# A change to a kernel

A Trainium2 kernel in raw Bass. Each change is traced through the code before it is run; then its result is given, and at the end why.

## The inputs

From the reference program:

~~~python
D_MODEL = 1024
BATCH = 1
SEQ = 256
DEPTH = 2
N_MIXERS = 2
EPS = 1e-6
LRU_WIDTH = 1280
LRU_BLOCKS = 10
LRU_BLOCK_W = LRU_WIDTH // LRU_BLOCKS
LRU_CONV = 4
LRU_C = 8.0
N_HEADS = 16
HEAD_DIM = 64
N_KV = 4
GROUP = N_HEADS // N_KV
N_BRANCH = 3
CMP_BLOCK = 32
CMP_STRIDE = 16
CMP_HIDDEN = 256
SEL_BLOCK = 64
N_SELECT = 8
WINDOW = 512
Q_BLOCK = 64
FORCED_BONUS = 1e4
NEG = -1e30
Q_COLS = N_HEADS * HEAD_DIM
KV_COLS = 2 * N_KV * HEAD_DIM
NSA_IN = Q_COLS + N_BRANCH * KV_COLS + N_BRANCH * N_HEADS
D_FF = 3072
FFN_CONV = 3
GRID_W = 64
CTX_LEN = 256
CONV_W = 512
CONV_K = 31
NA_HEADS = 8
NA_W = NA_HEADS * HEAD_DIM
NA_KH_MAX = 8
NA_KW = 16
NA_QCW = 16
NA_KCW = 32
NA_NCB = GRID_W // NA_QCW
GQA_Q_HEADS = 8
GQA_KV_HEADS = 2
GQA_Q_W = GQA_Q_HEADS * HEAD_DIM
GQA_KV_W = GQA_KV_HEADS * HEAD_DIM
Q_BLOCK_2 = 128
FFN_HIDDEN = ((8 * D_MODEL + 767) // 768) * 256
ROPE_THETA = 10000.0
NEG_2 = -1e30
IN_WIDTH = sum(IN_SPLITS)
_drawn_inputs = setup_inputs
def setup_inputs(seed=0):
    out = dict(first_inputs(seed))
    for name, value in second_inputs(seed + 1).items():
        if name != "x":
            out[name + "_2"] = value
    return out
def setup_inputs(seed=0):
    import zlib
    import numpy as np
    out = dict(_drawn_inputs(seed))
    spreads = {}
    factors = {'lru_gate_b': 3.116,
     'nsa_cmp_b1': 8.0,
     'ffn_conv_b': 3.666,
     'b_mod_2': 4.288,
     'norm1_g_2': 6.2,
     'norm2_g_2': 2.696,
     'conv_b_2': 8.0,
     'conv_ln_g_2': 6.082,
     'conv_ln_b_2': 8.0,
     'na_rpb_2': 8.0,
     'q_norm_g_2': 8.0,
     'k_norm_g_2': 8.0}
    for name, (base, spread) in spreads.items():
        noise = np.random.default_rng([zlib.crc32(name.encode()), seed]).standard_normal(out[name].shape)
        drawn = base * np.exp(spread * noise) if base else spread * noise
        out[name] = __import__('jax').numpy.asarray(drawn.astype(out[name].dtype))
    for name, factor in factors.items():
        out[name] = (out[name] * factor).astype(out[name].dtype)
    return out
~~~

## The kernel

This version passes the check below. Parts that the changes do not touch are left out, as marked.

~~~python
import numpy as np
import concourse.bass as bass
from concourse import mybir
from contextlib import ExitStack
F32 = mybir.dt.float32
F32R = mybir.dt.float32r
ALU = mybir.AluOpType
ACT = mybir.ActivationFunctionType
AX = mybir.AxisListType.X
P = 128
D = 1024
KD = D // P
S = 256
S2 = 2 * S
# ... lines 15 to 21 left out
HEADS = 16
DH = 64
# ... lines 24 to 29 left out
CW = 512
KC = CW // P
# ... lines 32 to 37 left out
TILES = 32
HALF = TILES // 2
SLOTS = 4
JOB = 8
SPLITS = 4
AHEAD = SPLITS - 1
BODIES = 2
# ... lines 45 to 52 left out
    return where
PARAM = columns([
    ("lru_g", KD), ("nsa_g", KD), ("ffn_g", 2 * KD), ("final_g", KD), ("norm1", 2 * KD), ("norm2", 2 * KD),
    ("final2", KD), ("lru_cw", KL * CONV_L), ("lru_cb", KL), ("gate_b", 2 * KL), ("a_param", KL),
    ("ffn_cw", 2 * KF1 * CONV_F), ("ffn_cb", 2 * KF1), ("cmp_b1", 4), ("cmp_pos", 2 * HALF),
    ("b_mod", 2 * 48), ("conv_w", 2 * KC * CONV_K), ("conv_b", 2 * KC), ("ln_g", 2 * KC), ("ln_b", 2 * KC),
# ... lines 59 to 65 stand in the diff
MOD_V = 3
STREAM = [("lru_in", 160, SPLIT), ("lru_gate", 20, DIRECT), ("mod0", TILES * (12 - MOD_V), DIRECT), ("lru_out", 80, DIRECT),
          ("ffn_in0", 384, SPLIT), ("ffn_out0", 192, SPLIT), ("nsa_q", 64, SPLIT), ("nsa_kv", 64, SPLIT),
          ("nsa_v", 32, SPLIT), ("nsa_gate", 8, SPLIT), ("mod0v", 32, VECTOR), ("cmp", 32, DIRECT), ("mod0v", 32, VECTOR), ("cmp", 32, DIRECT),
# ... lines 70 to 76 stand in the diff
        else:
            STREAM += [(f"gates{_l}{_b}", 64, SPLIT)]
        STREAM += [(f"branch{_l}{_b}", 32, DIRECT)]
    STREAM += [(f"out{_l}", 64, SPLIT), (f"mlp_in{_l}a", TILES * HALF_A, SPLIT), (f"mlp_out{_l}a", 16 * HALF_A, SPLIT),
               (f"mlp_in{_l}b", TILES * HALF_B, SPLIT), (f"mlp_out{_l}b", 16 * HALF_B, SPLIT)]
STAGE_HALVES, FIRST_JOB = {}, {}
# ... lines 83 to 100 left out
FIRST_HALF = {n: v[0] for n, v in STAGE_HALVES.items()}
LAST_JOB = {v: j for j, (v, _) in enumerate(JOBS)}
PLACE = {v: HALF_KIND[:v].count(HALF_KIND[v]) for v in range(HALVES)}
DOTS = 8
BANKS = [("lru_in", (5, 5, 5, 5)), ("lru_gate", (3, 3, 2, 2)), ("mod0", (0, 0, 0, 12 - MOD_V)), ("lru_out", (2,) * 4),
         ("ffn_in0", (12,) * 4), ("ffn_out0", (2,) * 4), ("nsa_q", (2,) * 4), ("nsa_kv", (2,) * 4),
# ... lines 107 to 114 stand in the diff
              (f"mlp_in{_l}b", (HALF_B,) * 4), (f"mlp_out{_l}b", (2,) * 4)]
USED, _c = {}, [0, 0, 0, 0]
for _name, _uses in BANKS:
    USED[_name] = list(_c)
    _c = [a + b for a, b in zip(_c, _uses)]
HIDDEN, _c = {}, 0
# ... lines 121 to 123 left out
class Count:
    def __init__(self, base=0):
        self.base, self.k, self.per, self.n = base, 0, 0, None
    def next(self, k=1):
        if self.n is None:
            self.base += k
            return self.base
        self.k += k
        return self.n * self.per + (self.base + self.k)
    def enter(self, per):
        self.per = per
# ... lines 135 to 141 left out
    for c, per in counts:
# ... lines 143 to 161 left out
def attention_jobs(layer=None):
    if layer is None:
        return [("nsa", t, p, q) for t in range(HEADS // 2) for q in range(2) for p in range(2)]
    tiles = (0, 2) if layer == 0 else (0,)
    return [(kind, t, p, q0 + q) for kind in ("gqa", "na") for t in range(4) for q0 in tiles for q in range(2) for p in range(2)]
# ... lines 167 to 182 left out
def used_pair(v, kind, q):
    n = len(key_blocks(kind, q)) * P
    return v.rearrange("p h (b k) -> p (h b) k", b=2)[:, :, 0:n] if kind == "nsa" else v[:, :, 0:n]
def program(nc, wstream, params_in, consts_in, rpb_in, c_in, x_in, out):
    ctx = ExitStack()
    with ctx:
        def sb(name, shape, kind=F32):
            return ctx.enter_context(nc.sbuf_tensor(name, shape, kind))
        def sem(name):
            return ctx.enter_context(nc.semaphore(name))
# ... lines 193 to 201 left out
        eps = sb("eps", [P, 1])
        rs = sb("rs", [P, S2])
        small = sb("small", [P, 320])
# ... lines 205 to 212 left out
        def part(at, *shape):
            n = int(np.prod(shape))
            assert at + n <= ARENA, at + n
            a = arena[:, at:at + n]
            if len(shape) == 2:
                a = a.rearrange("p (a b) -> p a b", b=shape[1])
            if len(shape) == 3:
                a = a.rearrange("p (a b c) -> p a b c", b=shape[1], c=shape[2])
            return a
        def par(name, i=0, n=1):
            return prm[:, PARAM[name] + i:PARAM[name] + i + n]
        def con(name, i, n):
            return cst[:, CONST[name] + i:CONST[name] + i + n]
        ident, rope = (con(n, 0, P) for n in ("ident", "rope"))
# ... lines 227 to 249 left out
        a_rpb = part(2304, 8 * 6, GRID)
        a_y = part(0, KD, S2)
        a_cy = part(5376, KC, S2)
        a_nak, a_nav, a_naq = (part(7424 + 2048 * i, 4, S2) for i in range(3))
        a_sig = part(7424, KD, S2)
        a_c = (part(4096, D), part(15616, D))
# ... lines 256 to 261 stand in the diff
        sq = part(17152, 4, S2)
        scaled = part(17152, 8, S)
        s_cm = small[:, 0:16]
        s_cs = small[:, 16:32]
        s_cr = small[:, 32:48]
        s_max = small[:, 48:56]
# ... lines 268 to 278 stand in the diff
        raw_used = sem("raw_used")
        weights_rounded, weights_ready, weights_used = (sem(n) for n in ("weights_rounded", "weights_ready", "weights_used"))
        pool_written = sem("pool_written")
        params_landed, x_landed, rpb_landed, ctx_landed = sem("params_landed"), sem("x_landed"), sem("rpb_landed"), sem("ctx_landed")
        acc_full = [sem(f"acc_full{b}") for b in range(4)]
        acc_free = [sem(f"acc_free{b}") for b in range(4)]
        squares_ready, sums_ready, root_ready = (sem(n) for n in ("squares_ready", "sums_ready", "root_ready"))
        h_rounded = sem("h_rounded")
        scaled_ready, h_ready = sem("scaled_ready"), sem("h_ready")
        act_tile_ready = sem("act_tile_ready")
        dve_tile_ready = sem("dve_tile_ready")
        silu_ready, mod_turned, mod_taken = sem("silu_ready"), sem("mod_turned"), sem("mod_taken")
        pe_aux_full, pe_aux_free = sem("pe_aux_full"), sem("pe_aux_free")
        operand_ready = sem("operand_ready")
        act_operand_ready = sem("act_operand_ready")
        score_full, score_max, prob_exp, prob_ready = (sem(n) for n in ("score_full", "score_max", "prob_exp", "prob_ready"))
        turned_full, turned_ready, o_full, o_free = (sem(n) for n in ("turned_full", "turned_ready", "o_full", "o_free"))
        dve_step, act_step, pool_step = sem("dve_step"), sem("act_step"), sem("pool_step")
# ... lines 297 to 302 stand in the diff
        rotated, centred = sem("rotated"), sem("centred")
        out_ready, out_stored = sem("out_ready"), sem("out_stored")
        block = ctx.enter_context(nc.Block())
        def split_jobs(one):
            def ahead(stage, g, turn=0):
                job = FIRST_JOB[stage] + g
                per = BODIES * TILES // JOB
                if isinstance(turn, int):
                    job, turn = job + per * turn, 0
                    if job + AHEAD > RUN_LAST[job]:
                        return
                one(job + AHEAD, turn)
# ... lines 315 to 322 left out
        def _(sp):
            sp.dma_start(x[:, :, 0:S], x_in[:, :, 0:S]).then_inc(x_landed, 16)
            def load(v, slot, tiles):
                src = wstream[v:v + 1, :, 0:tiles * P] if isinstance(v, int) else wstream[bass.ds(v, 1), :, 0:tiles * P]
                sp.dma_start(ring[:, slot, 0:tiles * P], src.rearrange("u p n -> (u p) n")).then_inc(landed[slot], 16)
            def free(v, turn):
                o = v - SLOTS
                if HALF_KIND[o] == SPLIT:
                    sp.wait_ge(weights_ready, turn * (SLOTS * HALF // JOB) + (LAST_JOB[o] + 1))
                elif HALF_KIND[o] == DIRECT:
                    sp.wait_ge(raw_used, turn * SLOTS + (PLACE[o] + 1))
                else:
                    sp.wait_ge(mod_summed, turn * SLOTS * DOTS + (PLACE[o] + 1) * DOTS)
# ... lines 336 to 396 left out
        def _(pe):
            state = {"release": None, "closing": None}
            squares, hr, taken = Count(), Count(), Count()
            oper, aoper = Count(), Count()
            jobs_done = Count()
            def mm(*a, **k):
                ins = nc.tensor.matmul(*a, **k)
                if state["release"]:
                    ins.then_inc(state["release"], 1)
                state["release"], state["closing"] = state["closing"], None
                return ins
            def raw(stage, turn=0):
                def tile(t, n=1):
                    half = STAGE_HALVES[stage][t // HALF]
                    if t % HALF == 0:
                        pe.wait_ge(landed[half % SLOTS], turn * 16 + 16 * (half // SLOTS + 1))
# ... lines 413 to 417 left out
            def job(stage, g, n=0):
                j = FIRST_JOB[stage] + g
                pe.wait_ge(weights_ready, n * 4 + (j + 1))
                def tile(t, count=1):
                    return [v[:, j % SPLITS, t * P:(t + count) * P] for v in (w_hi, w_lo)]
                return tile
# ... lines 424 to 432 left out
            def free(stage, b, n):
                pe.wait_ge(acc_free[b], n + USED[stage][b])
            def norm(N):
                for k in range(KD):
                    pe.wait_ge(squares_ready, squares.next())
                    ins = nc.tensor.matmul(psO[:, 0:N], ones[:], sq[:, k % 4, 0:N], start=k == 0, stop=k == KD - 1)
                    if k:
                        ins.then_inc(sums_ready, 1)
# ... lines 441 to 449 stand in the diff
                            pe.wait_ge(h_ready, hr.next(first))
                        ins = product(acc[m][:, 0:N], w(k), h_(k, 0, N), k == 0, k == KD - 1)
                    ins.then_inc(acc_full[m], 1)
# ... lines 453 to 464 stand in the diff
                            free(banks, first_bank + q, 0)
                        left, right = h_(k, q * P, (q + 1) * P), w(k % per * max(width // P, 1), max(width // P, 1))
                        ins = product(acc[first_bank + q][:, 0:width], left, [r[:, 0:width] for r in right], k == 0, k == KD - 1)
                        if k == KD - 1:
                            ins.then_inc(acc_full[first_bank + q], 1)
                job_done()
# ... lines 471 to 490 left out
            def modulation(l):
# ... lines 492 to 495 left out
                for n, j, i in steps(pe, 12 - MOD_V, (taken, 1)):
# ... lines 497 to 501 left out
                    pe.wait_ge(acc_free[3], n + (USED[stage][3] + 1))
                    pe.wait_ge(mod_taken, taken.next())
# ... lines 504 to 506 left out
            def softmax(layer=None):
                jobs = attention_jobs(layer)
                pairs = len(jobs) // 2
                base = jobs_done.base
                for v in range(pairs + 3):
                    if v < pairs:
# ... lines 513 to 516 left out
                        for p in range(2):
                            rows_ = slice(DH * p, DH * p + DH)
                            bank = score_pairs[v % 2][:, p, :]
# ... lines 520 to 529 left out
                    if v >= 4 and v % 2 == 0:
# ... lines 531 to 554 left out
                        for n in range(last + 1):
                            for p in range(2):
                                val, pr, first = terms[p][n]
# ... lines 558 to 601 left out
            for kv in range(2):
                pe.wait_ge(operand_ready, oper.next())
# ... lines 604 to 608 left out
            for m in range(2):
                pe.wait_ge(acc_free[m], USED["cmp"][m] + 1)
# ... lines 611 to 615 left out
            pe.wait_ge(operand_ready, oper.next())
# ... lines 617 to 621 left out
            pe.wait_ge(acc_free[0], USED["cmp2"][0] + 1)
            pe.wait_ge(acc_free[1], USED["cmp2"][1] + 1)
# ... lines 624 to 631 left out
            pe.wait_ge(operand_ready, oper.next(2))
# ... lines 633 to 637 left out
            softmax()
            pe.wait_ge(o_free, jobs_done.base // 4)
            hidden_out("nsa_out", KD, n_q, S, lambda k: None)
            ffn(1)
            def dual(l):
                N = S2 if l == 0 else S
# ... lines 644 to 660 stand in the diff
                        q = 2 * m + e
                        for k in range(KD):
# ... lines 663 to 691 stand in the diff
                    def between(m):
                        if (n, m) == (0, 3):
                            pe.wait_ge(conv_done, KC * (l + 1))
                            for c in range(KC):
                                ins = mm(psT[:, 0:N], ones[:], a_cy[:, c, 0:N], start=c == 0, stop=c == KC - 1)
                            ins.then_inc(pe_aux_full, 1)
                        if (n, m) == (1, 1):
                            for c in range(KC):
                                pe.wait_ge(act_operand_ready, aoper.next())
# ... lines 701 to 703 left out
                for br in range(3):
                    src = (a_naq, a_gq, a_cy)[br]
# ... lines 706 to 708 left out
                    if br == 2:
                        pe.wait_ge(act_operand_ready, aoper.next(KC))
# ... lines 711 to 715 left out
                hidden_out(f"out{l}", KD, [h_hi, h_lo], N, lambda k: pe.wait_ge(h_ready, hr.next()))
                norm(N)
                for p, units in (("a", HALF_A), ("b", HALF_B)):
                    for n, j, i in steps(pe, units, peel=int(p == "a")):
                        first = p == "a" and isinstance(n, int) and n == 0
# ... lines 721 to 727 left out
        def _(act):
            tiles, scaled_c, jobs_done, sums = Count(), Count(), Count(), Count()
            cen = Count()
            def full(stage, b, n):
                act.wait_ge(acc_full[b], n + (USED[stage][b] + 1))
            def freed(stage, b, n):
                act.wait_ge(acc_free[b], n + (USED[stage][b] + 1))
            def go(o, i, f, **k):
                return nc.scalar.activation(o, i, f, **k)
            def root_of(N, bank, width, summed, rows=P):
                act.wait_ge(*summed)
                go(rs[0:rows, 0:N], bank[0:rows, 0:N], ACT.Sqrt, scale=1.0 / width, bias=eps[0:rows, :]).then_inc(root_ready, 1)
# ... lines 740 to 768 left out
            def after(stage):
                return lambda k: freed(stage, k % 4, k // 4)
            def copy(stage, b, n, o, i, func=ACT.Copy, **k):
                full(stage, b, n)
                go(o, i, func, **k).then_inc(acc_free[b], 1)
# ... lines 774 to 796 left out
            for n in range(KL):
                go(l_b[:, n, :], l_r[:, n, :], ACT.Exp, scale=sca[:, 20 + n:21 + n])
                go(l_t[:, n, :], l_r[:, n, :], ACT.Tanh, scale=sca[:, 30 + n:31 + n]).then_inc(act_tile_ready, 1)
                if n % 3 == 2:
                    mod_row(0, n // 3)
            for n in range(KL):
                act.wait_ge(dve_tile_ready, tiles.next())
                go(l_t[:, n, :], l_t[:, n, :], ACT.Sqrt, scale=2.0).then_inc(act_tile_ready, 1)
                if n < 9 - MOD_V:
                    mod_row(0, 3 + n)
            def ffn(l, before):
# ... lines 808 to 810 left out
                for n, j, i in steps(act, 12):
                    ahead(st, 4 * j, i)
                    for e in range(2):
                        ahead(st, 4 * j + 1 + e, i)
                        freed(st, e, n)
                        act.wait_ge(acc_free[2 + e], n + USED[st][2 + e])
                        go(f_gelu[:, e, :], f_conv[:, e, :], ACT.Gelu_apprx_tanh).then_inc(act_tile_ready, 1)
# ... lines 818 to 820 left out
            def softmax(layer=None):
                jobs = attention_jobs(layer)
                pairs = len(jobs) // 2
                base = jobs_done.base
                for v in range(pairs + 4):
                    if 2 <= v < pairs + 2:
# ... lines 827 to 832 left out
                        go(used_pair(pT[:, (2 * u) % 4:(2 * u) % 4 + 2, :], kind, q), used_pair(turn_pair, kind, q), ACT.Copy).then_inc(turned_ready, 1)
                    if v < pairs:
                        kind, t, _, q = jobs[2 * v]
                        act.wait_ge(score_max, base // 2 + v + 1)
                        for p in range(2):
                            j = 2 * v + p
# ... lines 839 to 845 stand in the diff
                        kind, t, _, q = jobs[n]
                        out_ = (base + n) // 4
                        act.wait_ge(o_full, out_ + 1)
                        o = {"nsa": n_q, "na": a_naq, "gqa": a_gq}[kind]
                        go(o[:, t, q * P:(q + 2) * P], out_banks[out_ % 2][:, 0:S], ACT.Copy).then_inc(o_free, 1)
# ... lines 851 to 853 left out
            for s in range(2):
                go(n_c[s], n_c[s], ACT.Silu).then_inc(c_ready, 1)
# ... lines 856 to 875 left out
            for q in range(2):
                act.wait_ge(dve_tile_ready, tiles.next())
                go(s_p[:, q, 0:HEADS * NCMP], s_p[:, q, 0:HEADS * NCMP], ACT.Exp).then_inc(act_tile_ready, 1)
# ... lines 879 to 883 left out
            def dual(l):
                N = S2 if l == 0 else S
                if l == 0:
                    act.wait_ge(ctx_landed, 16)
                    dual_norm(S2, lambda k: act.wait_ge(first_done, k + 1), l, 0)
                else:
                    dual_norm(S2, after("mlp_out0b"), l, 0)
                for n in range(2):
                    for m in range(4):
                        ahead(f"in{l}", 4 * n + m)
                        if m >= 2:
                            e = m - 2
                            act.wait_ge(acc_free[e], USED[f"conv_in{l}"][e] + n)
# ... lines 897 to 927 stand in the diff
                        for m in range(4):
                            ahead(f"gates{l}{br}", 4 * n + m)
                            copy(f"gates{l}{br}", m, n, a_sig[:, 4 * n + m, 0:N], acc[m][:, 0:N], func=ACT.Sigmoid)
                            if (l, br, n, m) == (0, 0, 0, 0):
                                act.wait_ge(c_landed, 64)
                                for s in range(2):
                                    go(a_c[s], a_c[s], ACT.Silu).then_inc(c_ready, 1)
                            if (br, n, m) == (0, 1, 0):
                                for c in range(KC):
                                    act.wait_ge(centred, cen.next())
                                    go(s_p[:, c, 0:N], a_cy[:, c, 0:N], ACT.Square).then_inc(act_operand_ready, 1)
                            if (br, n, m) == (0, 1, 1):
                                root_of(N, psO, CW, (ln_summed, l + 1))
                    if br == 0:
                        for c in range(KC):
                            act.wait_ge(centred, cen.next())
                            go(a_cy[:, c, 0:N], a_cy[:, c, 0:N], ACT.Silu, scale=par("ln_g", l * KC + c),
                               bias=par("ln_b", l * KC + c)).then_inc(act_operand_ready, 1)
                    start_run(f"gates{l}{br + 1}" if br < 2 else f"out{l}")
                for m in range(KD):
                    freed(f"branch{l}2", m % 4, m // 4)
                    go(h_hi[:, m, 0:N], a_y[:, m, 0:N], ACT.Copy).then_inc(h_rounded, 1)
# ... lines 950 to 952 left out
                for p, units in (("a", HALF_A), ("b", HALF_B)):
                    st = f"mlp_in{l}{p}"
                    for n, j, i in steps(act, units):
                        for e in range(2):
                            ahead(st, 4 * j + e, i)
                            act.wait_ge(acc_free[2 + e], n + USED[st][2 + e])
# ... lines 959 to 967 left out
        def _(dve):
            V = nc.vector
            step, roots, at, sums, aux, turn_c, jobs_done, rounded, hn = (Count() for _ in range(9))
            def link(ins):
                ins.then_inc(dve_step, 1)
                dve.wait_ge(dve_step, step.next())
            def full(stage, b, n):
                dve.wait_ge(acc_full[b], n + (USED[stage][b] + 1))
# ... lines 976 to 983 left out
            def h_norm(N, gain, bias=None):
                inverse(N)
                tiles = [(k, s) for k in range(KD) for s in range(N // S)]
# ... lines 987 to 1051 left out
            link(V.tensor_scalar(par("q_g", 0, 2), par("q_g", 0, 2), DH ** -0.5, None, ALU.mult))
# ... lines 1053 to 1105 left out
            def ffn(l):
# ... lines 1107 to 1110 left out
                for n, j, i in steps(dve, 12, (step, 2 * CONV_F - 2), (at, 2)):
                    for e in range(2):
# ... lines 1113 to 1117 left out
                        for d in range(1, CONV_F):
# ... lines 1119 to 1122 left out
                            else:
                                ins.then_inc(acc_free[e], 1)
                    for e in range(2):
                        ahead(st, 4 * j + 2 + e, i)
                        full(st, 2 + e, n)
                        dve.wait_ge(act_tile_ready, at.next())
                        product(f"ffn{l}", n, e, f_prod[:, e, :], f_gelu[:, e, :], acc[2 + e][:, 0:S])
                residual(f"ffn_out{l}", KF1)
            def softmax(layer=None):
                jobs = attention_jobs(layer)
                pairs = len(jobs) // 2
                base = jobs_done.base
                for v in range(pairs + 1):
                    if v < pairs:
# ... lines 1137 to 1147 left out
                            link(ins)
                        if kind == "na" and q < 2:
                            for p in range(2):
                                head = 2 * t + p
                                bias = a_rpb[:, head * 6 + 2 - 2 * q:head * 6 + 6 - 2 * q, :].rearrange("p a b -> p (a b)")
                                sc = score_pairs[v % 2][:, p, 0:S]
# ... lines 1154 to 1161 stand in the diff
                        dve.wait_ge(prob_exp, base + 2 * v)
                        r_ = s_rec[:, i:i + 4] if kind == "nsa" else s_rec[:, i:i + 4:2]
                        link(V.reciprocal(r_, s_sum[:, i:i + 4] if kind == "nsa" else s_sum[:, i:i + 4:2]))
                        if kind == "nsa":
                            g = n_gate[:, q, HEADS:3 * HEADS].rearrange("p (b h) -> p h b", b=2)[:, head_of(kind, t, 0):head_of(kind, t, 1) + 1:GROUP, :]
                            r2 = r_.rearrange("p (h b) -> p h b", b=2)
# ... lines 1168 to 1183 left out
            for m in range(4):
# ... lines 1185 to 1190 left out
                ins.then_inc(acc_free[m], 1)
            for kv in range(2):
                dve.wait_ge(acc_free[2 * kv + 1], USED["nsa_kv"][2 * kv + 1] + 1)
# ... lines 1194 to 1199 left out
                ins.then_inc(operand_ready, 1)
# ... lines 1201 to 1249 left out
            def dual_residual(stage, l, gate, N, chunks):
                for m in range(KD):
# ... lines 1252 to 1257 left out
                    ins.then_inc(acc_free[m % 4], 1)
            def dual_norm(N, which, l):
                h_norm(N, lambda k, s: gn[:, which, s, k:k + 1], lambda k, s: mods[:, l, 24 * which + k, s:s + 1])
            def dual(l):
# ... lines 1262 to 1270 left out
                for n in range(2):
                    ahead(f"in{l}", 4 * n)
                    ahead(f"in{l}", 4 * n + 1)
                    for e in range(2):
                        ahead(f"in{l}", 4 * n + 2 + e)
                        full(f"conv_in{l}", e, n)
                        dve.wait_ge(acc_free[2 + e], USED[f"conv_in{l}"][2 + e] + n + 1)
                        V.tensor_tensor(a_u3[:, 2 * n + e, 0:ns, HALO:HALO + S], acc[e][:, 0:N].rearrange("p (s t) -> p s t", t=S),
                                        s_p[:, e, 0:N].rearrange("p (s t) -> p s t", t=S), ALU.mult).then_inc(acc_free[e], 1)
                for e in range(2):
                    dve.wait_ge(acc_free[e], USED[f"conv_in{l}"][e] + 2)
                cy = a_cy.rearrange("p c (s t) -> p c s t", t=S)
                def conv(c, j):
                    w = prm[:, bass.ds(j + (PARAM["conv_w"] + (l * KC + c) * CONV_K), 1)]
                    return V.scalar_tensor_tensor(out=cy[:, c, 0:ns, :], in0=a_u3[:, c, 0:ns, bass.ds(j, S)], scalar=w, in1=cy[:, c, 0:ns, :],
                                                  op0=ALU.mult, op1=ALU.add)
                for c in range(KC):
                    V.tensor_scalar(cy[:, c, 0:ns, :], a_u3[:, c, 0:ns, 0:S], par("conv_w", (l * KC + c) * CONV_K), par("conv_b", l * KC + c),
                                    ALU.mult, ALU.add).then_inc(dve_step, 1)
                def tap(j):
                    for c in range(KC):
# ... lines 1292 to 1300 stand in the diff
                step.base += (CONV_K - 1) * KC
# ... lines 1302 to 1327 stand in the diff
                    for g in range(8):
                        ahead(f"gates{l}{br}", g)
                        if (br, g) == (0, 4):
                            dve.wait_ge(pe_aux_full, aux.next())
                            link(V.tensor_scalar(rs[:, 0:N], psT[:, 0:N], 1.0 / CW, None, ALU.mult))
                            for c in range(KC):
                                V.tensor_tensor(a_cy[:, c, 0:N], a_cy[:, c, 0:N], rs[:, 0:N], ALU.subtract).then_inc(centred, 1)
                        if (br, g) == (0, 5):
                            inverse(N)
                            for c in range(KC):
                                V.tensor_tensor(a_cy[:, c, 0:N], a_cy[:, c, 0:N], rs[:, 0:N], ALU.mult).then_inc(centred, 1)
# ... lines 1339 to 1342 left out
                    for m in range(KD + 2 * (br == 2)):
# ... lines 1344 to 1347 left out
                        if br == 2 and m >= 2:
                            dve.wait_ge(h_rounded, rounded.next())
# ... lines 1350 to 1353 left out
                        if m < 4:
                            dve.wait_ge(acc_free[m], USED[f"gates{l}{br}"][m] + 2)
                        o, g, a = a_y[:, m, 0:N], a_sig[:, m, 0:N], acc[m % 4][:, 0:N]
                        if br == 0:
                            V.tensor_tensor(o, a, g, ALU.mult).then_inc(acc_free[m % 4], 1)
                        else:
                            link(V.tensor_tensor(s_p[:, m % 2, 0:N], a, g, ALU.mult))
                            V.tensor_tensor(o, o, s_p[:, m % 2, 0:N], ALU.add).then_inc(acc_free[m % 4], 1)
# ... lines 1362 to 1366 left out
                for p, units in (("a", HALF_A), ("b", HALF_B)):
                    st = f"mlp_in{l}{p}"
                    for n, j, i in steps(dve, units):
                        ahead(st, 4 * j, i)
                        ahead(st, 4 * j + 1, i)
                        for e in range(2):
                            ahead(st, 4 * j + 2 + e, i)
                            full(st, 2 + e, n)
                            dve.wait_ge(acc_free[e], n + (USED[st][e] + 1))
# ... lines 1376 to 1379 left out
            norm(S, lambda k: par("final2", k), f_out, out_ready)
def constants():
    c = np.zeros((P, CONST["end"]), np.float32)
    def put(name, a):
        a = a.reshape(P, -1)
# ... lines 1385 to 1391 stand in the diff
            r[i + 16, i] = -1.0
        else:
            r[i - 16, i] = 1.0
    put("rope", r)
    half = DH // 2
    freqs = np.power(np.float32(10000.0), -np.arange(0, half, 2, dtype=np.float32) / half).astype(np.float32)
# ... lines 1398 to 1407 left out
    end, centre = start + CMP_BLOCK - 1, start + (CMP_BLOCK - 1) / 2.0
# ... lines 1409 to 1418 left out
def tiles_of(w):
    k, m = w.shape
    return w.reshape(k // P, P, m // P, P).transpose(2, 0, 1, 3).reshape(-1, P, P)
def rows_of(w):
    k, m = w.shape
    return w.reshape(k // P, P, m // P, P).transpose(0, 2, 1, 3).reshape(-1, P, P)
def pairs(w, half, width=2 * P):
    return [tiles_of(np.concatenate([w[:, i:i + width], w[:, half + i:half + i + width]], axis=1)) for i in range(0, half, width)]
def weight_stream(a):
    out = np.zeros((HALVES, P, HALF, P), np.float32)
    tiles = {name: sum(s[1] for s in STREAM if s[0] == name) for name in STAGE_HALVES}
    def put(name, *parts):
        t = 0
        for part in parts:
            for tile in part:
                out[STAGE_HALVES[name][t // HALF], :, t % HALF, :] = tile
                t += 1
        assert tiles[name] == t, (name, t)
# ... lines 1437 to 1439 left out
    first = 12 - MOD_V
# ... lines 1441 to 1447 left out
    order = [head_of("nsa", t, p) for t in range(HEADS // 2) for p in range(2)]
# ... lines 1449 to 1452 left out
    g = np.zeros((D, P), np.float32)
    g[:, 0:48] = w[:, D + 1536:]
    put("nsa_gate", rows_of(g))
    put("cmp", *[tiles_of(a["nsa_cmp_w1"][0, i]) for i in range(2)])
    put("nsa_out", tiles_of(a["nsa_w_out"][0].reshape(HEADS, DH, D)[order].reshape(D, D)))
    order = [head_of("gqa", t, p) for t in range(4) for p in range(2)]
# ... lines 1459 to 1467 stand in the diff
            put(f"branch{l}{b}", tiles_of(rows))
        put(f"out{l}", tiles_of(a["w_out_2"][l]))
        w = pairs(a["w_ffn_in_2"][l], FF2)
        put(f"mlp_in{l}a", *w[:HALF_A])
        put(f"mlp_in{l}b", *w[HALF_A:])
        put(f"mlp_out{l}a", tiles_of(a["w_ffn_out_2"][l][:HALF_A * 2 * P]))
# ... lines 1474 to 1477 left out
    def put(name, v):
        v = v.reshape(P, -1)
        out[:, PARAM[name]:PARAM[name] + v.shape[1]] = v
# ... lines 1481 to 1495 left out
        put(name, np.concatenate([a[key].T, a[key].T], axis=0))
# ... lines 1497 to 1501 left out
def position_biases(rpb):
    r, qc = np.arange(P) // GRID, np.arange(P) % GRID
    rows = 4 + np.arange(6)[None, :] + (1 - r)[:, None]
# ... lines 1505 to 1525 left out
~~~

## The check

Each version is built for the chip and then run in the instruction-level simulator with its race detector on. The run must end, and the outputs must be finite and agree with the reference within bounds. A version can fail by a data race, a semaphore race, a deadlock, NaN or inf, wrong values, a read of memory that it has not written, or a refusal by the build. The simulator fills memory that was never written with NaN and refuses most reads of bytes that still belong to an earlier tile. The race detector takes semaphore waits and drains, with what follows from them, as order. Queue order serves between TensorE's matmuls and transposes, except in the row-tile case below; on another engine it does not order a compute instruction's write after an earlier compute instruction's read, whatever the distance. It also counts as data races, when nothing orders them, two engines on one PSUM bank and 32-partition quadrant, reads included; two matmuls from different row tiles of one tiling mode into one bank and quadrant; and two Pool instructions in which different Q7 cores both read or both write the same 16 partitions, the cores being counted from each operand's start partition. A wait on an engine's compute instruction covers its earlier compute instructions. Most reads of SBUF or PSUM bytes last written under another tensor's name are refused, padding included.

## Change 1, to the kernel above

~~~diff
--- before.py
+++ after.py
@@ -59,7 +59,7 @@
     ("q_g", 2), ("k_g", 2), ("c", 2 * KD), ("w2k", 2 * P), ("w2v", 2 * DH),
 ])
 CONST = columns([
-    ("ident", P), ("head_sel", 18), ("rope", P), ("cos", S), ("sin", S), ("causal", 2 * S),
+    ("ident", P), ("head_sel", 2), ("rope", P), ("cos", S), ("sin", S), ("causal", 2 * S),
     ("cmp_bias", 2 * HEADS * NCMP), ("cmp_mask", 2 * NCMP), ("na_mask", GRID),
 ])
 SPLIT, DIRECT, VECTOR = "split", "direct", "vector"
@@ -70,7 +70,7 @@
           ("mod0v", TILES * MOD_V - 64, VECTOR), ("nsa_out", 64, DIRECT),
           ("ffn_in1", 384, SPLIT), ("ffn_out1", 192, SPLIT)]
 for _l in range(DEPTH):
-    STREAM += [(f"in{_l}", 192, SPLIT), (f"in_gkv{_l}", 16, SPLIT)]
+    STREAM += [(f"in{_l}", 208, SPLIT)]
     for _b in range(3):
         if _l == 0:
             STREAM += [(f"gates{_l}{_b}", 32, SPLIT), ("mod1", 32, VECTOR), (f"gates{_l}{_b}", 32, SPLIT), ("mod1", 96, VECTOR)]
@@ -107,8 +107,8 @@
          ("nsa_v", (1, 1, 0, 0)), ("nsa_gate", (0, 0, 1, 1)), ("cmp", (1,) * 4),
          ("cmp2", (1, 1, 0, 0)), ("nsa_out", (2,) * 4), ("ffn_in1", (12,) * 4), ("ffn_out1", (2,) * 4)]
 for _l in range(DEPTH):
-    BANKS += [(f"conv_in{_l}", (2,) * 4), (f"naq{_l}", (1,) * 4), (f"nak{_l}", (1,) * 4), (f"nav{_l}", (1,) * 4),
-              (f"gq{_l}", (1,) * 4), (f"gkv{_l}", (1, 0, 1, 1))]
+    BANKS += [(f"conv_in{_l}", (2,) * 4), (f"gq{_l}", (1,) * 4), (f"gkv{_l}", (1, 0, 1, 1)),
+              (f"naq{_l}", (1,) * 4), (f"nak{_l}", (1,) * 4), (f"nav{_l}", (1,) * 4)]
     for _b in range(3):
         BANKS += [(f"gates{_l}{_b}", (2,) * 4), (f"branch{_l}{_b}", (2,) * 4)]
     BANKS += [(f"out{_l}", (2,) * 4), (f"mlp_in{_l}a", (HALF_A,) * 4), (f"mlp_out{_l}a", (2,) * 4),
@@ -256,6 +256,7 @@
         a_gq = part(13568, 4, S2)
         a_gk = part(15616, S2)
         a_gv = part(16640, 4, P)
+        k_sq = part(16128, S2)
         s_p = part(17152, 4, S2)
         n_pT = part(14112, 4, S2)
         a_pT = part(0, 4, S2)
@@ -268,11 +269,12 @@
         s_sum = small[:, 56:64]
         s_rec = small[:, 64:72]
         sca = small[:, 92:132]
+        head_root = small[:, 148:188]
         silc = small[:, 132:148].rearrange("p (k s) -> p k s", s=2)
         banks = ctx.enter_context(nc.psum_tensor("ps", [P, 8, 512], F32))
         ps = [banks[:, i, :] for i in range(8)]
         acc, psS, psT, psO = ps[0:4], ps[4:6], ps[6], ps[7]
-        head_rows, head_factors, head_turns = ps[4], (ps[5], ps[6]), (ps[7], ps[4])
+        head_turns, head_sums, key_factor = (ps[4], ps[5]), ps[6], ps[7]
         score_pairs, turn_pair, out_banks = (banks[:, 4:6, :], banks[:, 2:4, :]), banks[:, 6:8, :], (ps[0], ps[1])
         cmp_banks = (psS, (psT, psO))
         landed = [sem(f"landed{s}") for s in range(SLOTS)]
@@ -297,6 +299,7 @@
         c_landed, c_ready, mod_summed = sem("c_landed"), sem("c_ready"), sem("mod_summed")
         rpb_ready, rpb_place = sem("rpb_ready"), sem("rpb_place")
         head_summed, head_spread, head_turned = sem("head_summed"), sem("head_spread"), sem("head_turned")
+        rope_step = sem("rope_step")
         ones_ready, consts_landed = sem("ones_ready"), sem("consts_landed")
         conv_done, ln_summed = sem("conv_done"), sem("ln_summed")
         decay_ready, pads_ready, first_done = sem("decay_ready"), sem("pads_ready"), sem("first_done")
@@ -441,9 +444,9 @@
                     elif state["release"]:
                         ins.then_inc(state["release"], 1)
                         state["release"] = None
-            def gemm_group(banks, stage, u, n, N=S, first=0, between=None):
+            def gemm_group(banks, stage, u, n, N=S, first=0, between=None, first_job=None):
                 for m in range(4):
-                    w = job(stage, m, u)
+                    w = job(stage, m, u) if first_job is None else job(stage, first_job + m)
                     free(banks, m, n)
                     for k in range(KD):
                         if first and m == 0:
@@ -453,12 +456,14 @@
                     job_done()
                     if between:
                         between(m)
-            def turned_group(banks, first_bank, stage, tiles, width, wait=True):
+            def turned_group(banks, first_bank, stage, tiles, width, after=None):
                 per = JOB * P // width if width > P else KD
                 for k in range(KD):
                     if k % per == 0:
                         if k:
                             job_done()
+                            if after:
+                                after(k // per)
                         w = job(stage[0], stage[1] + k // per)
                     for q in range(tiles):
                         if k == 0:
@@ -644,17 +649,14 @@
                 norm(S2)
                 for n in range(2):
                     gemm_group(f"conv_in{l}", f"in{l}", n, n, first=2 * int(n == 0), N=N)
-                gemm_group(f"naq{l}", f"in{l}", 2, 0, N=N)
-                gemm_group(f"nak{l}", f"in{l}", 3, 0, N=S2)
-                turned_group(f"nav{l}", 0, (f"in{l}", 16), 4, 512)
-                gemm_group(f"gq{l}", f"in{l}", 5, 0, N=N)
-                w = job(f"in_gkv{l}", 0)
+                gemm_group(f"gq{l}", f"in{l}", 2, 0, N=N)
+                w = job(f"in{l}", 12)
                 free(f"gkv{l}", 0, 0)
                 for k in range(KD):
                     ins = product(acc[0][:], w(k), h_(k, 0, S2), k == 0, k == KD - 1)
                 ins.then_inc(acc_full[0], 1)
                 job_done()
-                w = job(f"in_gkv{l}", 1)
+                w = job(f"in{l}", 13)
                 for m in range(2):
                     free(f"gkv{l}", 2 + m, 0)
                     for e in range(2):
@@ -663,29 +665,36 @@
                             ins = product(acc[2 + m][:, e * P:(e + 1) * P], h_(k, q * P, (q + 1) * P), w(k), k == 0, k == KD - 1)
                     ins.then_inc(acc_full[2 + m], 1)
                 job_done()
-                for i, c in enumerate((4, 0, 1, 2, 3)):
-                    n = N if c < 4 else S2
-                    pe.wait_ge(act_operand_ready, aoper.next())
-                    ins = mm(head_rows[0:10, 0:n], con("head_sel", 8 - 2 * c, 10), s_p[:, i % 4, 0:n], start=i == 0, stop=i == 4)
-                    if i:
-                        ins.then_inc(head_summed, 1)
-                pe.wait_ge(operand_ready, oper.next())
-                for c in range(7):
+                def turn(c):
+                    src = a_gq[:, c, :] if c < 4 else a_gk
+                    bank = c if c < 4 else 0
+                    pe.wait_ge(acc_free[bank], USED[f"gq{l}" if c < 4 else f"gkv{l}"][bank] + 1)
                     if c >= 2:
-                        src = a_gq[:, c - 2, :] if c < 6 else a_gk
-                        pe.wait_ge(operand_ready, oper.next())
-                        if c >= 4:
-                            pe.wait_ge(rotated, 5 * l + c - 3)
-                        nc.tensor.matmul(head_turns[c % 2][:, 0:S], rope, src[:, 0:S], start=True, stop=True).then_inc(head_turned, 1)
-                    if c < 5:
-                        n = N if c < 4 else S2
-                        for e in range(2):
-                            row = ident[0:10, 2 * c + e:2 * c + e + 1].broadcast_to([10, DH])
-                            ins = nc.tensor.matmul(head_factors[c % 2][e * DH:(e + 1) * DH, 0:n], row, rs[0:10, 0:n], start=True, stop=True)
-                        ins.then_inc(head_spread, 1)
-                pe.wait_ge(rotated, 5 * (l + 1))
-                pe.wait_ge(acc_free[3], USED[f"gkv{l}"][3] + 1)
-                pe.wait_ge(acc_free[0], USED[f"gkv{l}"][0] + 1)
+                        pe.wait_ge(rotated, 6 * l + c - 1)
+                    nc.tensor.matmul(head_turns[c % 2][:, 0:S], rope, src[:, 0:S], start=True, stop=True).then_inc(head_turned, 1)
+                def head_squares():
+                    for b in range(4):
+                        tok = slice(b * P, (b + 1) * P)
+                        for c in range(4 if b < N // P else 0):
+                            nc.tensor.matmul(head_sums[:, 8 * b + 2 * c:8 * b + 2 * c + 2], s_p[:, c, tok], con("head_sel", 0, 2), start=True, stop=True)
+                        ins = nc.tensor.matmul(head_sums[:, 32 + 2 * b:34 + 2 * b], k_sq[:, tok], con("head_sel", 0, 2), start=True, stop=True)
+                    ins.then_inc(head_summed, 1)
+                def spread_key():
+                    pe.wait_ge(operand_ready, oper.next())
+                    for b in range(4):
+                        root = head_root[:, 32 + 2 * b:34 + 2 * b].unsqueeze(2).broadcast_to([P, 2, DH])
+                        ins = nc.tensor.matmul(key_factor[:, b * P:(b + 1) * P], root, ident, start=True, stop=True)
+                    ins.then_inc(head_spread, 1)
+                def in_nak(m):
+                    if m == 0:
+                        turn(4)
+                    if m == 1:
+                        head_squares()
+                gemm_group(f"naq{l}", f"in{l}", 14 // 4, 0, N=N, between=turn, first_job=14)
+                gemm_group(f"nak{l}", f"in{l}", 18 // 4, 0, N=S2, between=in_nak, first_job=18)
+                turned_group(f"nav{l}", 0, (f"in{l}", 22), 4, 512, after=lambda j: spread_key() if j == 2 else None)
+                pe.wait_ge(rotated, 6 * (l + 1))
+                pe.wait_ge(acc_free[3], USED[f"nav{l}"][3] + 1)
                 softmax(l)
                 pe.wait_ge(o_free, jobs_done.base // 4)
                 def conv_sums(n):
@@ -839,7 +848,8 @@
                             o, i = (used(w, kind, q) for w in (s_p[:, j % 4, :], score_pairs[v % 2][:, p, :]))
                             for br in range(2 if kind == "nsa" else 1):
                                 c = (j % 4) * 2 + br if kind == "nsa" else (j % 4) * 2
-                                ins = go(o[:, br, :], i[:, br, :], ACT.Exp, bias=s_max[:, c:c + 1], accum_out=s_sum[:, c:c + 1])
+                                factor = {"scale": head_root[:, 8 * q + 2 * t + p:8 * q + 2 * t + p + 1]} if kind == "gqa" else {}
+                                ins = go(o[:, br, :], i[:, br, :], ACT.Exp, bias=s_max[:, c:c + 1], accum_out=s_sum[:, c:c + 1], **factor)
                             ins.then_inc(prob_exp, 1)
                     if v >= 5 and v % 2 == 1:
                         n = 2 * (v - 5)
@@ -897,31 +907,33 @@
                             copy(f"conv_in{l}", m, n, s_p[:, e, 0:N], acc[m][:, 0:N], func=ACT.Sigmoid)
                 for m in range(4):
                     ahead(f"in{l}", 8 + m)
+                    if m < 2:
+                        act.wait_ge(acc_free[m], USED[f"conv_in{l}"][m] + 2)
+                    full(f"gq{l}", m, 0)
+                    go(s_p[:, m, 0:N], acc[m][:, 0:N], ACT.Square)
+                    copy(f"gq{l}", m, 0, a_gq[:, m, 0:N], acc[m][:, 0:N], func=ACT.Identity, scale=par("q_g", l))
+                ahead(f"in{l}", 12)
+                full(f"gkv{l}", 0, 0)
+                go(k_sq, acc[0][:], ACT.Square)
+                copy(f"gkv{l}", 0, 0, a_gk, acc[0][:], func=ACT.Identity, scale=par("k_g", l))
+                ahead(f"in{l}", 13)
+                for m in range(2):
+                    copy(f"gkv{l}", 2 + m, 0, a_gv[:, 2 * m:2 * m + 2, :].rearrange("p a b -> p (a b)"), acc[2 + m][:, 0:2 * P])
+                for m in range(4):
+                    ahead(f"in{l}", 14 + m)
                     copy(f"naq{l}", m, 0, a_naq[:, m, 0:N], acc[m][:, 0:N], scale=DH ** -0.5)
                 for m in range(4):
-                    ahead(f"in{l}", 12 + m)
+                    ahead(f"in{l}", 18 + m)
                     copy(f"nak{l}", m, 0, a_nak[:, m, :], acc[m][:])
+                    if m == 2:
+                        act.wait_ge(head_summed, l + 1)
+                        go(head_root[:, 0:2 * (N // DH)], head_sums[:, 0:2 * (N // DH)], ACT.Sqrt, scale=1.0 / DH, bias=eps[:])
+                        go(head_root[:, 32:40], head_sums[:, 32:40], ACT.Sqrt, scale=1.0 / DH, bias=eps[:]).then_inc(root_ready, 1)
                 for m in range(4):
-                    ahead(f"in{l}", 16 + m)
+                    ahead(f"in{l}", 22 + m)
                 for m in range(4):
                     copy(f"nav{l}", m, 0, a_nav[:, m, :], acc[m][:])
-                for m in range(4):
-                    ahead(f"in{l}", 20 + m)
-                    copy(f"gq{l}", m, 0, a_gq[:, m, 0:N], acc[m][:, 0:N])
-                ahead(f"in_gkv{l}", 0)
-                copy(f"gkv{l}", 0, 0, a_gk, acc[0][:])
-                ahead(f"in_gkv{l}", 1)
-                for m in range(2):
-                    copy(f"gkv{l}", 2 + m, 0, a_gv[:, 2 * m:2 * m + 2, :].rearrange("p a b -> p (a b)"), acc[2 + m][:, 0:2 * P])
-                freed(f"gkv{l}", 3, 0)
                 act.wait_ge(conv_done, KC * (l + 1))
-                for i, c in enumerate((4, 0, 1, 2, 3)):
-                    n = N if c < 4 else S2
-                    src = a_gq[:, c, :] if c < 4 else a_gk
-                    if i == 4:
-                        act.wait_ge(head_summed, 4 * l + 1)
-                    go(s_p[:, i % 4, 0:n], src[:, 0:n], ACT.Square).then_inc(act_operand_ready, 1)
-                root_of(S2, head_rows, DH, (head_summed, 4 * (l + 1)), rows=10)
                 softmax(l)
                 for br in range(3):
                     for n in range(2):
@@ -1154,8 +1166,12 @@
                                 ins = V.tensor_tensor(sc, sc, bias, ALU.add)
                             link(ins)
                         i = (v % 2) * 4
-                        V.tensor_reduce(s_max[:, i:i + 4] if kind == "nsa" else s_max[:, i:i + 4:2], used_pair(score_pairs[v % 2], kind, q),
-                                        AX, ALU.max, negate=True).then_inc(score_max, 1)
+                        top = s_max[:, i:i + 4] if kind == "nsa" else s_max[:, i:i + 4:2]
+                        ins = V.tensor_reduce(top, used_pair(score_pairs[v % 2], kind, q), AX, ALU.max, negate=True)
+                        if kind == "gqa":
+                            link(ins)
+                            ins = V.tensor_tensor(top, top, head_root[:, 8 * q + 2 * t:8 * q + 2 * t + 2], ALU.mult)
+                        ins.then_inc(score_max, 1)
                     if v >= 1:
                         kind, t, _, q = jobs[2 * v - 2]
                         i = ((v - 1) % 2) * 4
@@ -1292,9 +1308,23 @@
                         dve.wait_ge(dve_step, j * KC + (step.base + c - KC + 1))
                         conv(c, j).then_inc(dve_step, 1)
                 per_job = [2, 2, 2, 2, 2, 2, 1, 1]
-                with dve.Fori(0, 2) as i:
+                def rotate(c):
+                    src = (a_gq[:, c, :] if c < 4 else a_gk)[:, 0:S]
+                    dve.wait_ge(head_turned, 5 * l + c + 1)
+                    V.tensor_tensor(rs[:, 0:S], head_turns[c % 2][:, 0:S], con("sin", 0, S), ALU.mult)
+                    V.tensor_tensor(src, src, con("cos", 0, S), ALU.mult).then_inc(rope_step, 1)
+                    dve.wait_ge(rope_step, 5 * l + c + 1)
+                    V.tensor_tensor(src, src, rs[:, 0:S], ALU.add).then_inc(rotated, 1)
+                    dve.wait_ge(rotated, 6 * l + c + 1)
+                for i in range(2):
                     for g in range(8):
-                        ahead(f"in{l}", 8 + g, i)
+                        ahead(f"in{l}", 8 * i + 8 + g)
+                        if i == 1 and 1 <= g <= 5:
+                            rotate(g - 1)
+                        if (i, g) == (1, 6):
+                            dve.wait_ge(root_ready, roots.next())
+                            V.reciprocal(head_root[:, 0:2 * (N // DH)], head_root[:, 0:2 * (N // DH)])
+                            V.reciprocal(head_root[:, 32:40], head_root[:, 32:40]).then_inc(operand_ready, 1)
                         for t in range(per_job[g]):
                             tap(i * sum(per_job) + (sum(per_job[:g]) + t + 1))
                 tap(CONV_K - 2)
@@ -1302,26 +1332,11 @@
                 dve.wait_ge(dve_step, step.base)
                 for c in range(KC):
                     conv(c, CONV_K - 1).then_inc(conv_done, 1)
-                for g in range(2):
-                    ahead(f"in_gkv{l}", g)
+                for g in range(24, 26):
+                    ahead(f"in{l}", g)
                 dve.wait_ge(conv_done, KC * (l + 1))
-                dve.wait_ge(root_ready, roots.next())
-                V.reciprocal(rs[0:10, :], rs[0:10, :]).then_inc(operand_ready, 1)
-                for c in range(6):
-                    if c < 5:
-                        n = N if c < 4 else S2
-                        src = (a_gq[:, c, :] if c < 4 else a_gk)[:, 0:n]
-                        dve.wait_ge(head_spread, 5 * l + c + 1)
-                        V.scalar_tensor_tensor(out=src, in0=src, scalar=par("q_g" if c < 4 else "k_g", l), in1=head_factors[c % 2][:, 0:n],
-                                               op0=ALU.mult, op1=ALU.mult).then_inc(operand_ready, 1)
-                    if c:
-                        src = (a_gq[:, c - 1, :] if c < 5 else a_gk)[:, 0:S]
-                        dve.wait_ge(head_turned, 5 * l + c)
-                        V.tensor_tensor(s_p[:, 3, 0:S], head_turns[(c - 1) % 2][:, 0:S], con("sin", 0, S), ALU.mult).then_inc(dve_step, 1)
-                        link(V.tensor_tensor(src, src, con("cos", 0, S), ALU.mult))
-                        dve.wait_ge(dve_step, step.next())
-                        V.tensor_tensor(src, src, s_p[:, 3, 0:S], ALU.add).then_inc(rotated, 1)
-                        dve.wait_ge(rotated, 5 * l + c)
+                dve.wait_ge(head_spread, l + 1)
+                V.tensor_tensor(a_gk, a_gk, key_factor[:], ALU.mult).then_inc(rotated, 1)
                 softmax(l)
                 for br in range(3):
                     st = f"branch{l}{br}"
@@ -1385,7 +1400,7 @@
         c[:, CONST[name]:CONST[name] + a.shape[1]] = a
     put("ident", np.eye(P))
     p = np.arange(P)
-    put("head_sel", (p[:, None] // DH == np.arange(18)[None, :] - 8).astype(np.float32))
+    put("head_sel", (p[:, None] // DH == np.arange(2)[None, :]).astype(np.float32))
     r = np.zeros((P, P))
     for i in range(P):
         if i % 32 < 16:
@@ -1459,9 +1474,8 @@
     for l in range(DEPTH):
         w = a["w_in_2"][l]
         o = np.cumsum([0, 1024, 512, 512, 512, 512, 128, 128, 3072])
-        put(f"in{l}", *pairs(w[:, 0:1024], 512), tiles_of(w[:, o[1]:o[2]]), tiles_of(w[:, o[2]:o[3]]), rows_of(w[:, o[3]:o[4]]),
-            tiles_of(w[:, o[4]:o[5]].reshape(D, 8, DH)[:, order].reshape(D, CW)))
-        put(f"in_gkv{l}", tiles_of(w[:, o[5]:o[6]]), rows_of(w[:, o[6]:o[7]]))
+        put(f"in{l}", *pairs(w[:, 0:1024], 512), tiles_of(w[:, o[4]:o[5]].reshape(D, 8, DH)[:, order].reshape(D, CW)),
+            tiles_of(w[:, o[5]:o[6]]), rows_of(w[:, o[6]:o[7]]), tiles_of(w[:, o[1]:o[2]]), tiles_of(w[:, o[2]:o[3]]), rows_of(w[:, o[3]:o[4]]))
         for b, (name, at) in enumerate((("w_na_out_2", 1), ("w_gqa_out_2", 2), ("w_conv_out_2", 0))):
             put(f"gates{l}{b}", tiles_of(w[:, o[7] + at * D:o[7] + (at + 1) * D]))
             rows = a[name][l].reshape(8, DH, D)[order].reshape(CW, D) if name == "w_gqa_out_2" else a[name][l]
~~~

### Trace

1. Inventory, in diff order.
 - `head_sel` shrinks to 2 columns. Stream `in{l}` becomes 208 tiles and absorbs `in_gkv`.
 - `BANKS` puts gq and gkv before naq, nak and nav.
 - `k_sq` is added at arena 16128..16640. `head_root` is added at `small[:, 148:188]`.
 - `head_turns` are now banks 4 and 5, `head_sums` bank 6, `key_factor` bank 7. Semaphore `rope_step` is added.
 - `gemm_group` gets `first_job`; `turned_group` gets `after`.
 - PE gets `turn`, `head_squares`, `spread_key`.
 - ACT's Exp takes a `scale` pointer for gqa. ACT squares straight from PSUM and makes roots into `head_root`.
 - DVE multiplies the max by the factor, gets `rotate`, unrolls the tap loop, takes reciprocals and scales `a_gk`.
 - The constants and the weight order follow.

2. Stream and jobs. 208/8 = 26 jobs: conv 0..7, gq 8..11, gkv 12 and 13, naq 14..17, nak 18..21, nav 22..25. `put` writes pairs, gq, k, v, naq, nak, nav in that order, 64+32+8+8+32+32+32 = 208. Consistent.

3. Bank counts. Does ACT's first increment of `acc_free[0]` race with DVE's conv increments? `act.wait_ge(acc_free[m], USED[f"conv_in{l}"][m] + 2)` precedes it for m = 0, 1. The same wait orders the Square into `s_p[:, 0:2]` after DVE's reads of the sigmoids. Closed.

4. `k_sq` and `s_p` into PE. `k_sq` fills the gap between `a_gk` (15616..16128) and `a_gv` (from 16640). `head_squares` has no wait of its own. However, `turn(0..3)` wait for `USED[gq][c] + 1`, and `turn(4)` at nak m = 0 waits for gkv's bank 0; those increments sit on the Identity copies that ACT issues after the Squares. Every square is covered before nak m = 1. The next writer of `s_p`, softmax's Exp, follows ACT's `head_summed` wait. Closed.

5. Rotation. `turn(c)` for c >= 2 waits for `rotated` at 6l+c-1, which is rotate(c-2) done; so bank 4 or 5 is free. In `rotate`, the wait on `rope_step` at 5l+c+1 covers both products before the add, and the wait on `rotated` covers the add before `rs` is rewritten. Per layer there are five adds plus the key product, six, agreeing with `6 * (l + 1)`. The first write of `rs` follows the taps' `dve_step` waits, which cover h_norm's reads. Closed.

6. Could the new waits deadlock? At i = 1, g = 1 DVE has passed ahead(17), so job 20 is prepared; rotate(0) needs only turn(0), after job 14. At g = 5, ahead(21) has prepared job 24; turn(4) comes after job 18. At g = 6, `root_ready` needs nak job 20, prepared at g = 1. `spread_key` waits for the reciprocals before job 24, and DVE issues those without needing job 24. No cycle appears.

7. Counters. Removed: five `aoper.next()` with five Square increments, and the extra `operand_ready` increments with their waits. For the head factors, one increment on each of `operand_ready`, `root_ready`, `head_summed` and `head_spread` per layer remains, with matching waits. `link(ins)` in softmax advances `step` with its increment. Consistent.

8. Operands. The [P, 2, DH] broadcast gives 128 stationary columns with ident as moving operand; each output is 128 columns of bank 7. The small matmuls into bank 6 all use `start=True`. The Trainium skill's PSUM page says such a start clears bits, not data, so earlier columns keep their sums. ACT's per-partition scale pointer is legal by the skill's ScalarE page.

9. Mathematics of deferring the factor. It is one positive number per token and head, so it commutes with the rotation and with the maximum; `head_root` is per query partition at score time. Column `8*q + 2*t + p` matches the sum's `8*b + 2*c` plus the head half. Sound as a layout.

10. Are all columns that softmax reads written? `head_squares` fills `head_sums` at 8b + 2c..8b + 2c + 1. In layer 0, N = 512, `N // P` = 4, so b runs 0..3 and q columns are 0..31; key columns are 32..39. ACT then runs
 `go(head_root[:, 0:2 * (N // DH)], head_sums[:, 0:2 * (N // DH)], ACT.Sqrt, ...)`.
 With DH = 64, N // DH = 8 and the slice is 0:16. The second Sqrt covers 32:40. Columns 16..31 of `head_root` get no root. DVE's reciprocals use the same slices, 0:16 and 32:40, so they do not fill them either.

11. Are columns 16..31 read? `attention_jobs(0)` uses tiles (0, 2), so q runs 0..3. For gqa, t = 0, q = 2, `V.tensor_tensor(top, top, head_root[:, 16:18], ALU.mult)` reads columns 16 and 17, and Exp takes columns 16 and 17 as scale. With q = 3, t = 3 the read is 30..31. All sixteen are read on every schedule. For layer 1, N = 256, the slice is 0:8 while q = 1 reads 8..15, which hold layer 0's reciprocals: wrong values too.

12. What is in those bytes? They are `small[:, 164:180]`. Printed views of `small` end at 148 apart from `head_root`, and no printed line writes above that. Views in left-out lines could reach it; that cannot be settled. On the printed lines the columns were never written and hold NaN. The product for `s_max` and the Exp's scale for tokens 256..511 read them: reads of memory that it has not written. Those context tokens supply layer 1's keys and values. Stale finite data there would instead give wrong values.

13. Weighing. Ordering, banks, jobs and counters close. The short slice `2 * (N // DH)`, half of the 32 columns needed, is certain on every schedule and bites first in layer 0's gqa blocks 2 and 3. The forecast is a failure by NaN on the way. Wrong values remain possible if an unseen view wrote the bytes, as does a report of the unwritten read itself.

Verdict before the run: it produces NaN or inf (chance of passing: 4 in 100).

### Result

The version was refused by the build.

~~~text
AssertionError: matmul: the stationary operand (lhsT) lowers to [[320, 128], [1, 2], [0, 64]], which must be a [K, M] pattern with exactly one free dimension (got 3 dims including the partition dim); slice or rearrange lhsT so its free dims merge (the compiler back end: "RHS AP can only have one free dimension")
  line 695, in dual: turned_group(f"nav{l}", 0, (f"in{l}", 22), 4, 512, after=lambda j: spread_key() if j == 2 else None)
  line 466, in turned_group: after(k // per)
  line 695, in <lambda>: turned_group(f"nav{l}", 0, (f"in{l}", 22), 4, 512, after=lambda j: spread_key() if j == 2 else None)
  line 686, in spread_key: ins = nc.tensor.matmul(key_factor[:, b * P:(b + 1) * P], root, ident, start=True, stop=True)
~~~

## Trying a fix

The build refuses `spread_key`: its `lhsT` is [[320, 128], [1, 2], [0, 64]], partition row of `small`, two heads at step 1, then 64 copies at step 0. Steps 1 and 0 cannot merge, and a stationary operand may have one free dimension. Step 8 counted the 128 columns only. One matmul per head, into its 64 output partitions, keeps the product; the kernel did so before.

Steps 10 and 11 found a second fault: `2 * (N // DH)` gives 16 and 8 where 32 and 16 columns are read.

A third is likely, resting on the left-out `job_done`: a release seems to ride on the next product. Then `turn(2)` waits for `rotate(0)`, behind `ahead` 17, whose job 20 reuses job 16's slot, released only after `turn(2)`. Rotating before `ahead` breaks that cycle.

~~~diff
--- before.py
+++ after.py
@@ -683,6 +683,7 @@
                     pe.wait_ge(operand_ready, oper.next())
                     for b in range(4):
-                        root = head_root[:, 32 + 2 * b:34 + 2 * b].unsqueeze(2).broadcast_to([P, 2, DH])
-                        ins = nc.tensor.matmul(key_factor[:, b * P:(b + 1) * P], root, ident, start=True, stop=True)
+                        for e in range(2):
+                            root = head_root[:, 32 + 2 * b + e:33 + 2 * b + e].broadcast_to([P, DH])
+                            ins = nc.tensor.matmul(key_factor[e * DH:(e + 1) * DH, b * P:(b + 1) * P], root, ident, start=True, stop=True)
                     ins.then_inc(head_spread, 1)
                 def in_nak(m):
@@ -928,5 +929,5 @@
                     if m == 2:
                         act.wait_ge(head_summed, l + 1)
-                        go(head_root[:, 0:2 * (N // DH)], head_sums[:, 0:2 * (N // DH)], ACT.Sqrt, scale=1.0 / DH, bias=eps[:])
+                        go(head_root[:, 0:8 * (N // P)], head_sums[:, 0:8 * (N // P)], ACT.Sqrt, scale=1.0 / DH, bias=eps[:])
                         go(head_root[:, 32:40], head_sums[:, 32:40], ACT.Sqrt, scale=1.0 / DH, bias=eps[:]).then_inc(root_ready, 1)
                 for m in range(4):
@@ -1319,10 +1320,10 @@
                 for i in range(2):
                     for g in range(8):
-                        ahead(f"in{l}", 8 * i + 8 + g)
                         if i == 1 and 1 <= g <= 5:
                             rotate(g - 1)
+                        ahead(f"in{l}", 8 * i + 8 + g)
                         if (i, g) == (1, 6):
                             dve.wait_ge(root_ready, roots.next())
-                            V.reciprocal(head_root[:, 0:2 * (N // DH)], head_root[:, 0:2 * (N // DH)])
+                            V.reciprocal(head_root[:, 0:8 * (N // P)], head_root[:, 0:8 * (N // P)])
                             V.reciprocal(head_root[:, 32:40], head_root[:, 32:40]).then_inc(operand_ready, 1)
                         for t in range(per_job[g]):
~~~

Each stationary operand now has one free dimension of step 0, and the two halves fill all 128 partitions of bank 7; the last matmul still signals `head_spread`. The roots and reciprocals cover 32 columns in layer 0 and 16 in layer 1, as read. `rotate(c)` needs only `turn(c)` after job 14 + c, with job 19 + c already prepared, so the swap adds no cycle. The remaining risk is a fault in left-out lines, such as another user of `small` or of the gap at 16128. Chance of passing: 70 in 100.

The patched version passed the check.

The run confirms that the patched version builds and passes; it was not run on a chip. No hunk ran alone, so the slice and order hunks are not proven separately, and the order hunk rests on a guess at the left-out `job_done`. The patch cures the refusal and keeps the change. It gives up four wide matmuls per layer for eight half-width ones, and DVE's preparing of jobs 20 to 24 ahead of the rotations. A written, contiguous copy of the repeated roots could serve as `lhsT` instead.

## Why change 1 failed

The deciding rule comes from the message: a stationary operand is a [K, M] pattern with one free dimension, whatever its total size. It is applied while the program is traced, at the first call of `spread_key`. Before the change, `row` broadcast a single column of `ident` to `[10, DH]`, and a loop over `e` gave each half its own matmul. The second fault stands in the printed slices: the Sqrt and the reciprocal must both cover every query column read later, eight for each 128-token block.

On a chip. The build refuses this version, so no program exists and nothing reaches a chip.

The trace in hindsight. Step 8 went wrong: "The [P, 2, DH] broadcast gives 128 stationary columns with ident as moving operand". It took a product of sizes as enough for the operand and never wrote out the steps. The removed `row` code pointed to the form in use.

Steps 10 and 11 found a fault that stands in the printed code, and the patched version mends it in both the Sqrt and the reciprocal. What that fault would have produced was not run; step 12 left open what the bytes held. Step 13 ranked it first although a refusal by the build comes before any execution.

Step 6's "No cycle appears" was not sound on the printed lines, because it did not ask what `ahead` itself waits for. `mm` and `norm` hang a pending release on a later matmul, while `turn` calls `nc.tensor.matmul` without one. The cycle that the try draws from this is inferred, since `job_done` and the body behind `one` are not printed and the failing version never ran. The pass of the patched version agrees with it but does not prove it. Step 13's "Ordering, banks, jobs and counters close" inherits the same gap.

To carry over. When a change passes a view, broadcast or not, as a matmul's stationary operand, write out its [step, count] pairs and check that the free dims merge into one; do this before ranking any run-time fault.
